# A change to a kernel

A Trainium2 kernel in raw Bass. Each change is traced through the code before it is run; then its result is given, and at the end why.

## The inputs

From the reference program:

~~~python
D_MODEL = 1024
BATCH = 1
SEQ = 2048
DEPTH = 1
CHUNK = 64
Q_BLOCK = 128
D_MIX = D_MODEL
GDN_HEADS = 4
GDN_HEAD_DIM = 128
GDN_WIDTH = GDN_HEADS * GDN_HEAD_DIM
FOX_HEADS = 8
FOX_HEAD_DIM = (D_MIX - GDN_WIDTH) // FOX_HEADS
FOX_WIDTH = FOX_HEADS * FOX_HEAD_DIM
CONV_K = 4
DEEP_ALPHA = (2.0 * DEPTH) ** 0.25
DEEP_BETA = (8.0 * DEPTH) ** -0.25
LN_EPS = 1e-5
NORM_EPS = 1e-6
IN_SIZES = (3 * GDN_WIDTH, GDN_WIDTH, GDN_HEADS, GDN_HEADS,
            FOX_WIDTH, FOX_WIDTH, FOX_WIDTH, FOX_WIDTH, FOX_HEADS)
IN_COLS = sum(IN_SIZES)
kernel_name = "hymba_gdn_fox_deepnorm_layer"
_drawn_inputs = setup_inputs
def setup_inputs(seed: int = 0) -> dict:
    key = jax.random.key(seed)
    ks = jax.random.split(key, 11)
    x = jax.random.normal(ks[0], (BATCH, SEQ, D_MODEL), jnp.float32)
    col_scale = np.concatenate([
        np.ones(2 * GDN_WIDTH), np.full(GDN_WIDTH, DEEP_BETA),
        np.ones(GDN_WIDTH + 2 * GDN_HEADS),
        np.ones(2 * FOX_WIDTH), np.full(FOX_WIDTH, DEEP_BETA),
        np.ones(FOX_WIDTH + FOX_HEADS)]).astype(np.float32)
    w_in = (jax.random.normal(ks[1], (DEPTH, D_MODEL, IN_COLS), jnp.float32)
            * (D_MODEL ** -0.5) * jnp.asarray(col_scale))
    conv_w = jax.random.normal(ks[2], (DEPTH, CONV_K, 3 * GDN_WIDTH), jnp.float32) * (CONV_K ** -0.5)
    a_log = jnp.log(jax.random.uniform(ks[3], (DEPTH, GDN_HEADS), jnp.float32, 1.0, 16.0))
    dt = jnp.exp(jax.random.uniform(ks[4], (DEPTH, GDN_HEADS), jnp.float32,
                                    float(np.log(1e-3)), float(np.log(1e-1))))
    dt_bias = dt + jnp.log(-jnp.expm1(-dt))
    gdn_norm_w = 1.0 + 0.1 * jax.random.normal(ks[5], (DEPTH, GDN_HEAD_DIM), jnp.float32)
    fox_f_bias = jax.random.uniform(ks[6], (DEPTH, FOX_HEADS), jnp.float32, 1.0, 4.0)
    w_out = (jax.random.normal(ks[7], (DEPTH, D_MIX, D_MODEL), jnp.float32)
             * (D_MIX ** -0.5) * DEEP_BETA)
    ln_g = 1.0 + 0.1 * jax.random.normal(ks[8], (DEPTH, D_MODEL), jnp.float32)
    ln_b = 0.1 * jax.random.normal(ks[9], (DEPTH, D_MODEL), jnp.float32)
    return {"x": x, "w_in": w_in, "conv_w": conv_w, "a_log": a_log, "dt_bias": dt_bias,
            "gdn_norm_w": gdn_norm_w, "fox_f_bias": fox_f_bias, "w_out": w_out,
            "ln_g": ln_g, "ln_b": ln_b}
def setup_inputs(seed=0):
    import zlib
    import numpy as np
    out = dict(_drawn_inputs(seed))
    spreads = {}
    factors = {'fox_f_bias': 127.24}
    for name, (base, spread) in spreads.items():
        noise = np.random.default_rng([zlib.crc32(name.encode()), seed]).standard_normal(out[name].shape)
        drawn = base * np.exp(spread * noise) if base else spread * noise
        out[name] = __import__('jax').numpy.asarray(drawn.astype(out[name].dtype))
    for name, factor in factors.items():
        out[name] = (out[name] * factor).astype(out[name].dtype)
    return out
~~~

## The kernel

This version passes the check below. Parts that the changes do not touch are left out, as marked.

~~~python
from contextlib import ExitStack
import numpy as np
import concourse.bass as bass
from concourse import mybir
F32 = mybir.dt.float32
F32R = mybir.dt.float32r
BF16 = mybir.dt.bfloat16
ALU = mybir.AluOpType
ACT = mybir.ActivationFunctionType
AX = mybir.AxisListType
P = 128
SEQ = 2048
D_MODEL = 1024
KT = D_MODEL // P
# ... lines 15 to 17 left out
GH, GD = 4, 128
FH, FD = 8, 64
CONV_K = 4
DEEP_ALPHA = 2.0 ** 0.25
# ... lines 22 to 37 left out
BLOCK = 512
PER = BLOCK // CHUNK
HALF = CHUNK // 2
ARENA = 11276
LATE = 8
XS = 4
ORDER = ([("gate", 0), ("za", 0), ("za", 1)] + [(kind, h) for h in range(GH) for kind in ("v", "k", "q")]
# ... lines 45 to 48 left out
W_OF = {"gate": lambda j: 0, "q": lambda j: 1 + j, "k": lambda j: 5 + j, "v": lambda j: 9 + j, "za": lambda j: 13 + j,
# ... lines 50 to 91 left out
def project(nc, io, scr):
    with ExitStack() as ctx:
        def sb(name, shape, dt=F32):
            return ctx.enter_context(nc.sbuf_tensor(name, shape, dt))
        taken = []
        def sem(name):
            taken.append(nc.alloc_semaphore(name=name))
            return taken[-1]
        def sems(name, n):
            return [sem(f"{name}{i}") for i in range(n)]
# ... lines 102 to 108 left out
        x_hi = sb("x_hi", [P, KT, SEQ], F32R)
        x_lo = sb("x_lo", [P, KT, SEQ], F32R)
        w_raw = sb("w_raw", [P, KT * P])
# ... lines 112 to 137 left out
        early = carve(A, [(f"xs{i}", SEQ) for i in range(XS)])
        xs = [early[f"xs{i}"] for i in range(XS)]
        gate = carve(A, [("y", SEQ), ("mag", SEQ), ("log", SEQ), ("mask", SEQ), ("neg", SEQ), ("sel", P)])
        pre = carve(A, [("u0", 516), ("u1", 516), ("u2", 516), ("res0", BLOCK), ("res1", BLOCK),
                        ("res2", BLOCK), ("sq", BLOCK), ("kn", BLOCK), ("vb", BLOCK), ("kend", BLOCK), ("kT", SEQ),
                        ("DT0", BLOCK), ("DT1", BLOCK), ("DT2", BLOCK), ("DTb", BLOCK),
                        ("grow0", BLOCK), ("grow1", BLOCK), ("brow0", BLOCK), ("brow1", BLOCK)])
# ... lines 145 to 149 left out
        res = [pre[f"res{i}"] for i in range(3)]
# ... lines 151 to 156 left out
        kT = pre["kT"].rearrange("p (b i t) -> p b i t", b=4, t=P)
        N3 = inv["N"].rearrange("p (s c) -> p s c", c=HALF)
        X3 = inv["X"].rearrange("p (c d) -> p c d", d=HALF)
        banks = [ctx.enter_context(nc.psum_tensor(f"bank{i}", [P, BLOCK], F32)) for i in range(8)]
        def four(i):
            return banks[i][:].rearrange("p (i t) -> p i t", t=P)
# ... lines 163 to 168 stand in the diff
             "gate_consts_landed", "gate_consts_set", "pads_set", "sel_zeroed"))
        bank_free = sems("bank_free", 8)
        ring_ready, ring_stored = sems("ring_ready", RING), sems("ring_stored", RING)
        z_tanh = sem("z_tanh")
        (gate_y, gate_mag, gate_exp, gate_ln, gate_log, gate_scaled, gate_mult_ready, scan_mask_set, gate_cum, neg_ready,
         beta_ready, gates_stored, cols_in_psum, cols_ready, gcol_ready, last_in_psum, kdec_arg, decays_ready) = (sem(n) for n in (
# ... lines 175 to 177 left out
        u_ready, tap_ready, conv_step, conv_ready, tanh_ready, res_ready = (
            sem(n) for n in ("u_ready", "tap_ready", "conv_step", "conv_ready", "tanh_ready", "res_ready"))
        (tv_done, vb_ready, sqk_ready, ssk_done, tk_done, kk_ready, rk_ready, kn_ready, tn_done, kT_ready, kend_ready,
         gap_ready, DT_ready, DTb_ready, sqq_ready, ssq_done, gq_done, qe_ready, LT_ready,
         intra_ready) = (sem(n) for n in (
# ... lines 183 to 185 left out
        grow_landed, brow_landed = sems("grow_landed", 2), sems("brow_landed", 2)
        stored = {n: sems(f"stored_{n}", 2) for n in ("vb", "kend", "LT")}
        q_stored = sems("stored_q", 3)
        intra_stored, cols_stored = sems("stored_intra", 3), sem("cols_stored")
        kT_stored = sems("stored_kT", 4)
        inv_landed, X_set, inv_mul, inv_add, XT_turned, inv_stored = (
            sem(n) for n in ("inv_landed", "X_set", "inv_mul", "inv_add", "XT_turned", "inv_stored"))
        feat_of = {"za": ZA_T, "zb": ZB_T, "fv": VB_T}
        RING_OF = {"vb": 0, "kend": 1, "LT": 2}
        def before_overwrite(eng, name, m):
            if m == 0:
                eng.wait_ge(ring_stored[RING_OF[name]], 32)
            if m >= 2:
                eng.wait_ge(stored[name][m % 2], 16 * (m // 2))
        def ring_free(eng, r):
# ... lines 201 to 204 left out
            for name, i in RING_OF.items():
                if r == 2 * RING + i:
                    eng.wait_ge(stored[name][0], 16 * 8)
        def ring_home(s, e):
            kind, j, b = what_of(s)
            cut = slice(b * BLOCK, (b + 1) * BLOCK)
            if kind in feat_of:
                return scr["feat"][feat_of[kind] + j][:, cut]
            return scr[{"fq": "q_", "fk": "k_"}[kind] + ("hi", "lo")[e]][j][:, cut]
        with nc.Block() as block:
# ... lines 215 to 233 stand in the diff
                sp.dma_start(gate_mult[DECAY:DECAY + GH, :], io["a_log"]).then_inc(gate_consts_landed, 16)
                for k in range(4, KT):
                    load_x(k)
                load_w(2)
                sp.dma_start(taps[:], io["taps"]).then_inc(taps_landed, 16)
                sp.dma_start(ident[:], io["ident"]).then_inc(consts_landed, 16)
                sp.dma_start(late[:], io["masks"][:, LATE, :]).then_inc(consts_landed, 16)
                def load_grow(m):
                    h, b = BLOCKS_M[m]
                    cut = slice(b * BLOCK, (b + 1) * BLOCK)
                    if m >= 2:
                        sp.wait_ge(gap_ready, 4 * (m - 1))
                    sp.dma_start(pre[f"grow{m % 2}"], scr["gates"][DECAY + h:DECAY + h + 1, cut].broadcast_to([P, BLOCK]))\
                      .then_inc(grow_landed[m % 2], 16)
                def load_brow(m):
                    h, b = BLOCKS_M[m]
                    cut = slice(b * BLOCK, (b + 1) * BLOCK)
                    if m >= 2:
                        sp.wait_ge(DTb_ready, m - 1)
                    sp.dma_start(pre[f"brow{m % 2}"], scr["gates"][BETA + h:BETA + h + 1, cut].broadcast_to([P, BLOCK]))\
# ... lines 254 to 258 left out
                for s in range(1, END):
                    if s % 4 == 3 and s > 4 and s // 4 + 2 < N_TILES:
                        load_w(s // 4 + 2)
# ... lines 262 to 293 left out
                    if s == INV_FIRST - 2:
                        for i in range(2):
                            for n in ("vb", "kend", "LT"):
                                sp.wait_ge(stored[n][i], 16 * 8)
# ... lines 298 to 303 left out
                        for hf in range(2):
                            cut = slice(hf * HALF, (hf + 1) * HALF)
                            for h in range(GH):
                                at = hf * HALF + h * NCH
                                sp.dma_start(N3[at:at + NCH], scr["g_LT"][:, cut, h, cut]).then_inc(inv_landed, 16)
                    if s == N_SLOTS - 8:
                        sp.wait_ge(XT_turned, 1)
                        for hf in range(2):
                            cut = slice(hf * HALF, (hf + 1) * HALF)
                            for h in range(GH):
                                at = hf * HALF + h * NCH
                                sp.dma_start(scr["g_XT"][:, cut, h, :], N3[at:at + NCH]).then_inc(inv_stored, 16)
# ... lines 316 to 324 left out
            def _(pe):
                def prepass(s, q):
                    for m, (h, b) in enumerate(BLOCKS_M):
                        sv, sk, sq_at = (SLOT_OF[kind, h, b] for kind in CONVS)
                        if q == 1 and s == sv + 2:
                            pe.wait_ge(res_ready, CONV_N[sv] + 1)
# ... lines 331 to 336 left out
                        if q == 1 and s == sk + 2:
# ... lines 338 to 344 left out
                            pe.wait_ge(res_ready, CONV_N[sk] + 1)
# ... lines 346 to 360 left out
                        if q == 0 and s == sq_at + 2:
                            pe.wait_ge(res_ready, CONV_N[sq_at] + 1)
# ... lines 363 to 368 left out
                            for i in range(PER):
                                q_i = res[CONV_N[sq_at] % 3][:, i * P:(i + 1) * P]
# ... lines 371 to 373 left out
                        if q == 1 and s == sq_at + 2:
# ... lines 375 to 378 left out
                            for i in range(PER):
                                mm = pe.matmul(banks[B_SS][:, PER + i:PER + i + 1], sq[:, i, :], ones[:], start=True, stop=True)
                            mm.then_inc(ssq_done, 1)
                def gate_columns(s, q):
                    if s == GATE_T_SLOT and q == 2:
                        pe.wait_ge(beta_ready, 1)
                        pe.wait_ge(consts_landed, 32)
                        for bk in range(4):
                            pe.wait_ge(bank_free[3 + bk], 1)
                            for i in range(4):
                                c = 4 * bk + i
                                mm = pe.transpose(banks[3 + bk][:, i * P:i * P + GATES], logs[0:GATES, c * P:(c + 1) * P],
                                                  ident[0:GATES, 0:GATES])
                            mm.then_inc(cols_in_psum, 1)
                    if s == GATE_T_SLOT + 2 and q == 2:
                        pe.wait_ge(gcol_ready, 2)
# ... lines 395 to 411 stand in the diff
                        if s < N_SLOTS:
                            if b == 0 and k % 4 == 0:
                                pe.wait_ge(w_split, 2 * i + k // 4 + 1)
                            if k == 0:
                                pe.wait_ge(bank_free[bank_of(s)], bank_uses(s))
                            for n, (w, x) in enumerate(((w_hi, x_hi), (w_hi, x_lo), (w_lo, x_hi))):
                                mm = pe.matmul(banks[bank_of(s)][:], w[:, i % 2, k * P:(k + 1) * P],
                                               x[:, k, b * BLOCK:(b + 1) * BLOCK],
                                               start=(k == 0 and n == 0), stop=(k == KT - 1 and n == 2))
                            if k == KT - 1:
                                mm.then_inc(projected, 1)
# ... lines 423 to 426 left out
            def _(pool):
# ... lines 428 to 435 left out
                def split(t):
                    par = t % 2
                    for part in range(2):
                        cut = slice(part * KT * P // 2, (part + 1) * KT * P // 2)
                        pool.wait_ge(w_hi_ready, 2 * t + part + 1)
                        pool.tensor_tensor(w_lo[:, par, cut], w_raw[:, cut], w_hi[:, par, cut].bitcast(F32), ALU.subtract)\
                            .then_inc(w_split, 1)
                split(0)
                split(1)
                pool.wait_ge(x_split, KT)
# ... lines 446 to 449 left out
                for s in range(1, END):
# ... lines 451 to 458 left out
                    for m, (h, b) in enumerate(BLOCKS_M):
# ... lines 460 to 465 left out
                        if s == sq_at + 2:
# ... lines 467 to 469 left out
                            pool.tensor_tensor(DTb[m % 2], DT[m % 3], brow[m % 2], ALU.mult).then_inc(DTb_ready, 1)
                    if s == INV_FIRST - 2:
                        for i in range(2):
                            for n in ("vb", "kend", "LT"):
                                pool.wait_ge(stored[n][i], 16 * 8)
# ... lines 475 to 479 left out
                        pool.wait_ge(ssq_done, 16)
                        pool.memset(inv["X"], 0.0).then_inc(X_set, 1)
                        pool.wait_ge(X_set, 1)
                        pool.memset(inv["X"][:, 0::HALF + 1], 1.0).then_inc(X_set, 1)
            @block.scalar
# ... lines 485 to 498 stand in the diff
                   .then_inc(gate_mult_ready, 1)
                high_part(2)
                act.wait_ge(gate_y, 4)
                act.activation(mag[0:GATES, :], y[0:GATES, :], ACT.Abs).then_inc(gate_mag, 1)
                act.wait_ge(gate_mag, 1)
# ... lines 504 to 511 left out
                def evac(s):
                    kind, j, b = what_of(s)
                    bank = banks[bank_of(s)]
                    r = RING_AT[s]
                    if kind != "gate":
                        act.wait_ge(projected, s + 1)
                    if kind in CONVS:
# ... lines 519 to 530 left out
                        act.wait_ge(res_ready, n)
                        act.activation(acc, bank[:], ACT.Copy, scale=taps[:, TAP_OF[kind] + j, 3:4]).then_inc(tap_ready, 1)
                        if b < 3:
                            if n > 0:
                                act.wait_ge(conv_ready, max(n - 2, 0) if b == 1 else n)
                            act.activation(u[1 + b % 2][:, 1:4], bank[:, BLOCK - 3:], ACT.Copy).then_inc(bank_free[bank_of(s)], 1)
                        else:
                            act.wait_ge(tap_ready, n + 1)
                            act.sem_inc(bank_free[bank_of(s)], 1)
# ... lines 540 to 546 left out
                    elif kind == "fv":
# ... lines 548 to 550 left out
                        act.sem_inc(bank_free[bank_of(s)], 1)
                for s in range(1, END):
# ... lines 553 to 561 left out
                    if s == GATE_T_SLOT + 3:
                        act.wait_ge(last_in_psum, 1)
                        act.activation(flat(elast), banks[6][:, 0:NCH * GH], ACT.Exp).then_inc(decays_ready, 1)
                        act.wait_ge(kdec_arg, 1)
                        act.activation(kdec[:], kdec[:], ACT.Exp).then_inc(decays_ready, 1)
                    for m, (h, b) in enumerate(BLOCKS_M):
                        sk, sq_at = SLOT_OF["k", h, b], SLOT_OF["q", h, b]
                        if s == sk + 2:
                            act.wait_ge(res_ready, CONV_N[sk] + 1)
# ... lines 571 to 574 left out
                            act.activation(flat(sq), res[CONV_N[sk] % 3], ACT.Square).then_inc(sqk_ready, 1)
                        if s == sk + 4:
# ... lines 577 to 580 left out
                            act.activation(flat(kT[:, b]), banks[B_TN][:], ACT.Copy).then_inc(kT_ready, 1)
                        if s == sq_at + 2:
                            act.wait_ge(res_ready, CONV_N[sq_at] + 1)
# ... lines 584 to 586 left out
                            act.activation(flat(sq), res[CONV_N[sq_at] % 3], ACT.Square).then_inc(sqq_ready, 1)
                    if is_conv(s - 1):
                        n = CONV_N[s - 1]
                        act.wait_ge(conv_ready, n + 1)
                        if n >= 3:
# ... lines 592 to 597 left out
                            else:
                                act.wait_ge(gq_done, m + 1)
                                act.wait_ge(q_stored[n % 3], 16 * sum(ORDER[t // 4][0] == "q" and CONV_N[t] % 3 == n % 3
                                                                      for t in CONV_SLOTS[:n]))
                        act.activation(res[n % 3], acc, ACT.Tanh, scale=0.5).then_inc(tanh_ready, 1)
# ... lines 603 to 618 left out
                            before_overwrite(act, "kend", m)
                            for i in range(PER):
                                act.activation(kend[m % 2][:, i, :], kn[:, i, :], ACT.Copy,
                                               scale=kdec[:, PER * b + i, h:h + 1]).then_inc(kend_ready, 1)
                    if s == INV_LAST + 1:
                        act.wait_ge(inv_add, INV_STEPS)
# ... lines 625 to 632 stand in the diff
                dve.wait_ge(x_split, KT)
                dve.memset(mask[0:GATES, :], 1.0).then_inc(scan_mask_set, 1)
                dve.wait_ge(scan_mask_set, 1)
                dve.memset(mask[DECAY:DECAY + GH, :].rearrange("p (c t) -> p c t", t=CHUNK)[:, :, 0:1], 0.0)\
                   .then_inc(scan_mask_set, 1)
                dve.wait_ge(gate_consts_set, 2)
                dve.wait_ge(gate_consts_landed, 48)
                for b in range(4):
                    dve.wait_ge(projected, b + 1)
                    dve.tensor_scalar(y[0:GATES, b * BLOCK:(b + 1) * BLOCK], banks[b][0:GATES, :], gate_bias[:], gate_sign[:],
                                      ALU.add, ALU.mult).then_inc(gate_y, 1)
                    dve.wait_ge(gate_y, b + 1)
                    dve.sem_inc(bank_free[b], 1)
                def gate_logs():
                    dve.wait_ge(gate_ln, 1)
                    dve.scalar_tensor_tensor(mag[0:GATES, :], y[0:GATES, :], 0.0, logs[0:GATES, :], ALU.min, ALU.subtract)\
                       .then_inc(gate_log, 1)
                def gate_scales():
                    dve.wait_ge(gate_log, 1)
                    dve.wait_ge(gate_mult_ready, 1)
                    dve.tensor_scalar(y[0:GATES, :], mag[0:GATES, :], gate_mult[:], None, ALU.mult).then_inc(gate_scaled, 1)
                def gate_scan():
                    dve.wait_ge(gate_scaled, 1)
                    dve.wait_ge(scan_mask_set, 2)
                    dve.tensor_tensor_scan(logs[0:GATES, :], mask[0:GATES, :], y[0:GATES, :], 0.0, ALU.mult, ALU.add)\
                       .then_inc(gate_cum, 1)
                def gate_columns():
                    dve.wait_ge(consts_landed, 32)
                    for bk in range(4):
                        dve.wait_ge(cols_in_psum, bk + 1)
                        src = banks[3 + bk][:].rearrange("p (c r) -> p c r", c=4)
                        cut = slice(4 * bk, 4 * bk + 4)
# ... lines 665 to 667 left out
                        dve.tensor_copy(gcol[:, cut, GH:], src[:, :, DECAY:DECAY + GH]).then_inc(cols_ready, 1)
                def gate_products():
                    dve.wait_ge(gcol_ready, 1)
                    dve.tensor_tensor(bexp, gexp, qe, ALU.mult).then_inc(gcol_ready, 1)
                def gate_decays():
                    dve.wait_ge(last_in_psum, 1)
                    dve.wait_ge(decays_ready, 1)
                    dve.tensor_tensor(kdec[:], banks[6][:, 0:NCH * GH].rearrange("p (c h) -> p c h", h=GH), gcol[:, :, GH:],
                                      ALU.subtract).then_inc(kdec_arg, 1)
                def z_product(s):
# ... lines 678 to 683 left out
                    dve.sem_inc(bank_free[bank_of(s)], 1)
                def low_part(s):
# ... lines 686 to 693 left out
                    dve.sem_inc(bank_free[bank_of(s)], 1)
# ... lines 695 to 710 left out
                def conv_end(s):
# ... lines 712 to 714 left out
                    dve.scalar_tensor_tensor(res[n % 3], res[n % 3], 1.0, acc, ALU.add, ALU.mult).then_inc(res_ready, 1)
                def before_conv(s):
                    for m, (h, b) in enumerate(BLOCKS_M):
                        sv, sk, sq_at = (SLOT_OF[kind, h, b] for kind in CONVS)
                        cut = slice(PER * b, PER * (b + 1))
                        if s == sv + 3:
                            dve.wait_ge(tv_done, m + 1)
                            before_overwrite(dve, "vb", m)
                            dve.tensor_tensor(vb[m % 2], four(B_VG), wide(gcol[:, cut, h], P), ALU.mult).then_inc(vb_ready, 1)
# ... lines 724 to 730 left out
                        if s == sq_at + 3:
                            dve.wait_ge(ssq_done, m + 1)
                            dve.tensor_scalar(qe[:, cut, h], banks[B_SS][:, PER:2 * PER], GD * NORM_EPS, 4 * GD * NORM_EPS ** 2,
                                              ALU.mult, ALU.add).then_inc(qe_ready, 1)
                def after_conv(s):
                    for m, (h, b) in enumerate(BLOCKS_M):
                        if s == SLOT_OF["k", h, b] + 2:
# ... lines 738 to 740 left out
                            dve.tensor_scalar(kk[:], banks[B_SS][:, 0:PER], 4 * NORM_EPS, None, ALU.add).then_inc(kk_ready, 1)
                        if s == SLOT_OF["q", h, b] + 2:
                            dve.wait_ge(gq_done, m + 1)
                            dve.wait_ge(DTb_ready, m + 1)
                            dve.scalar_tensor_tensor(DTb[m % 2], four(B_VG), -1.0, DTb[m % 2], ALU.mult, ALU.mult).then_inc(LT_ready, 1)
                            dve.tensor_tensor(DT[m % 3], four(B_KC), DT[m % 3], ALU.mult).then_inc(intra_ready, 1)
                def inverse(j):
                    rows, cols = INV_STEPS - j, j + 1
                    step = inv["tmp"][:, 0:rows * cols].rearrange("p (c d) -> p c d", d=cols)
# ... lines 750 to 754 left out
                    dve.tensor_tensor(step, N3[:, j, j + 1:].unsqueeze(2).broadcast_to([P, rows, cols]),
                                      X3[:, j:j + 1, 0:cols].broadcast_to([P, rows, cols]), ALU.mult).then_inc(inv_mul, 1)
                    dve.wait_ge(inv_mul, j + 1)
                    below = X3[:, j + 1:, 0:cols]
                    dve.tensor_tensor(below, below, step, ALU.add).then_inc(inv_add, 1)
# ... lines 760 to 802 left out
def first_unit(G):
    return UNITS.index((G // NB, G % NB, 0))
def last_unit(G):
    return first_unit(G) + 4 * (G % NB) + 3
def aux_items():
    at = {}
    def put(s, item):
        at.setdefault(max(s, -1), []).append(item)
    def slot_of(n):
        if n < 4:
            return -1
        if n < 12:
            return (n - 4) // 3
        if n < 24:
            return 3 + (n - 12) // 2
        return 9 + (n - 24) * 10 // 16 if n < 40 else n - LEAD
    for i in range(4):
        for b in range(4):
            put(2 * PER_HEAD * i - 36 + 5 * b if i else (-1, 2, 8, 18)[b], ("v", i, b))
    n = 0
    for G in range(N_GROUPS):
        g = G % NB
        for a in range(4):
# ... lines 826 to 832 stand in the diff
AUX_AT = aux_items()
AUX_AT[-1].sort(key=lambda item: ("max", "row", "v").index(item[0]))
AUX = [x for s in sorted(AUX_AT) for x in AUX_AT[s]]
AUX_INDEX = {x: n for n, x in enumerate(AUX)}
ROW_SLOT = {item[1]: s for s in AUX_AT for item in AUX_AT[s] if item[0] == "row"}
def unit(s):
# ... lines 839 to 841 left out
    return h, g, kb, off, d >= 0, slice(0 if d == 3 else P, 2 * P)
def mix(nc, io, scr):
    with ExitStack() as ctx:
        def sb(name, shape, dt=F32):
            return ctx.enter_context(nc.sbuf_tensor("m_" + name, shape, dt))
        def bank(name):
            return ctx.enter_context(nc.psum_tensor("m_" + name, [P, 512], F32))
        def sem(name):
            return ctx.enter_context(nc.semaphore("m_" + name))
        def sems(name, n):
            return [sem(f"{name}{i}") for i in range(n)]
# ... lines 853 to 890 left out
        S, R2, vn, o, osq, on = (sb(n, [P, GH, P]) for n in ("S", "R2", "vn", "o", "osq", "on"))
# ... lines 892 to 897 left out
        (consts_landed, forget_landed, cols_in_psum, fcol_ready, max_rows_set, q_rows_set, ones_set, consts_split,
         K_rows_set, ident_landed) = (sem(n) for n in (
             "consts_landed", "forget_landed", "cols_in_psum", "fcol_ready", "max_rows_set", "q_rows_set", "ones_set",
             "consts_split", "K_rows_set", "ident_landed"))
        K1_landed, K2_landed, Q_landed = sems("K1_landed", 2), sems("K2_landed", 2), sems("Q_landed", 4)
        QM_landed, zb_landed, yb_stored = sems("QM_landed", 2), sems("zb_landed", 2), sems("yb_stored", 2)
        (v_landed, aux_ready, aux_used, v_hi_ready, v_ready, mcol_ready, max_diag_ready, row_ready,
         scores_ready, p_ready, p_hi_ready, p_lo_ready, pv_done, den_ready, rcol_ready, rec_diag_ready, gated_ready,
         yb_ready) = (sem(n) for n in (
# ... lines 907 to 909 left out
        keep_landed, norm_landed, half_w_ready, S_zeroed, XT_zeroed, causal_ready = (sem(n) for n in (
            "keep_landed", "norm_landed", "half_w_ready", "S_zeroed", "XT_zeroed", "causal_ready"))
        chunk_landed, za_landed, ya_stored = sems("chunk_landed", 2), sems("za_landed", 2), sems("ya_stored", 2)
        (e1_done, T1_ready, e2_done, XT_ready, ks_done, R2_ready, vn_done, vn_ready, intra_masked, qs_done, qs_ready, o_done,
         o_ready, d_done, S_ready, osq_ready, so_sum, so_ready, ro_ready, on_ready, ty_done, ya_ready) = (sem(n) for n in (
# ... lines 915 to 925 left out
        with nc.Block() as block:
            @block.sync
            def _(sp):
# ... lines 929 to 934 left out
                def cut(G):
# ... lines 936 to 1014 left out
            def _(pe):
# ... lines 1016 to 1053 left out
                def scores(s):
                    h, g, kb, off, diagonal, cut = unit(s)
# ... lines 1056 to 1151 left out
            def _(act):
# ... lines 1153 to 1155 left out
                def chain(item, n):
# ... lines 1157 to 1165 left out
                    elif item == "QS":
# ... lines 1167 to 1170 left out
                        for h in range(GH):
                            last = act.activation(o[:, h, :], rb4[:, h, :], ACT.Copy, scale=gexp[:, n, h:h + 1])
# ... lines 1173 to 1246 left out
            def _(dve):
# ... lines 1248 to 1258 left out
                def do_aux(item):
# ... lines 1260 to 1264 left out
                    if kind == "v":
                        i, blk = what
                        cut = slice(blk * 4, blk * 4 + 4)
# ... lines 1268 to 1304 left out
                    else:
# ... lines 1306 to 1312 left out
                        dve.sem_inc(aux_used, 1)
                def finish(h, g):
# ... lines 1315 to 1321 left out
                    dve.tensor_tensor(gated[G % 2][:], pv[G % 2][0:FD, :], zb[G % 2][:], ALU.mult).then_inc(gated_ready, 1)
                def chain(item, n):
                    t = R[n % 2]
                    if item == "KS":
                        if n == 0:
                            dve.wait_ge(keep_landed, 16)
                            dve.wait_ge(norm_landed, 16)
                            dve.tensor_scalar(half_w[:], norm_w[:], 0.5, None, ALU.mult).then_inc(half_w_ready, 1)
                        dve.wait_ge(ks_done, n + 1)
                        for h in range(GH):
                            last = dve.scalar_tensor_tensor(R2[:, h, :], rb4[:, h, :], bexp[:, n, h:h + 1], t["vb"][:, h, :],
                                                            ALU.mult, ALU.add)
                        last.then_inc(R2_ready, 1)
                    elif item == "O":
                        dve.wait_ge(o_done, n + 1)
                        dve.tensor_tensor(o[:], rb4, o[:], ALU.add).then_inc(o_ready, 1)
                    elif item == "D":
                        dve.wait_ge(d_done, n + 1)
                        for h in range(GH):
                            last = dve.scalar_tensor_tensor(S[:, h, :], S[:, h, :], elast[:, n, h:h + 1], rb4[:, h, :],
                                                            ALU.mult, ALU.add)
                        last.then_inc(S_ready, 1)
                    elif item == "TY":
# ... lines 1345 to 1347 left out
                        dve.scalar_tensor_tensor(t["za"][:], rb4, half_w[:], t["za"][:], ALU.mult, ALU.mult).then_inc(ya_ready, 1)
                def sums(n):
# ... lines 1350 to 1353 left out
                    dve.scalar_tensor_tensor(so[:], so[:], 1.0 / GD, qe[:, n, :], ALU.mult, ALU.add).then_inc(so_ready, 1)
                def normed(n):
                    dve.wait_ge(ro_ready, n + 1)
                    done(dve, ty_done, n - 1)
                    dve.tensor_tensor(on[:], o[:], wide(ro[:], P), ALU.mult).then_inc(on_ready, 1)
                for item in AUX_AT[-1]:
                    if item[0] == "row":
                        dve.wait_ge(cols_in_psum, 1)
                        dve.tensor_scalar(fcol[:].rearrange("p h c -> p c h"), st[0][:, 0:NCH * FH].rearrange("p (c h) -> p c h", h=FH),
                                          -1.0, None, ALU.mult).then_inc(fcol_ready, 1)
                    do_aux(item)
                for s in range(END_SLOT + 1):
# ... lines 1366 to 1371 left out
                    for at, step in ((3, sums), (5, normed)):
                        item, n = CHUNK_AT.get(s - at, (None, 0))
                        if item == "O":
                            step(n)
def project_out(nc, io, scr, out):
    TILES = SEQ // P
    WIDE = 4
    with ExitStack() as ctx:
        def sb(name, shape, dt=F32):
            return ctx.enter_context(nc.sbuf_tensor("o_" + name, shape, dt))
        def sem(name):
            return ctx.enter_context(nc.semaphore("o_" + name))
        def sems(name, n):
            return [sem(f"{name}{i}") for i in range(n)]
        w_raw = [sb(f"w_raw{i}", [P, D_MODEL]) for i in range(KT)]
        w_hi = sb("w_hi", [P, KT, D_MODEL], F32R)
        w_lo = sb("w_lo", [P, KT, D_MODEL], F32R)
        ln_g, ln_b = sb("ln_g", [P, D_MODEL]), sb("ln_b", [P, D_MODEL])
        y = [sb(f"y{i}", [P, KT, P]) for i in range(2)]
        y_hi = [sb(f"y_hi{i}", [P, KT, P], F32R) for i in range(WIDE)]
        y_lo = [sb(f"y_lo{i}", [P, KT, P], F32R) for i in range(WIDE)]
        x = [sb(f"x{i}", [P, D_MODEL]) for i in range(2)]
        h = [sb(f"h{i}", [P, D_MODEL]) for i in range(2)]
        scaled = [sb(f"scaled{i}", [P, D_MODEL]) for i in range(2)]
        res = [sb(f"res{i}", [P, D_MODEL]) for i in range(2)]
        stats = sb("stats", [P, 2, 6])
        mv = sb("mv", [P, 2])
        rstd0, rstd = sb("rstd0", [P, 1]), sb("rstd", [P, 1])
        half = sb("half", [P, 1])
# ... lines 1401 to 1409 stand in the diff
        with nc.Block() as block:
            @block.sync
            def _(sp):
                def load_y(t):
                    if t >= 2:
                        sp.wait_ge(y_lo_ready, t - 1)
                    sp.dma_start(y[t % 2][:], mixed[t]).then_inc(y_landed[t % 2], 16)
                def load_x(t):
                    if t >= 2:
                        sp.wait_ge(h_ready, t - 1)
# ... lines 1420 to 1426 stand in the diff
                load_y(2)
                sp.dma_start(w_raw[3][:], io["w_out"][3]).then_inc(w_landed[3], 16)
                load_y(3)
                for k in (5, 7):
                    sp.dma_start(w_raw[k][:], io["w_out"][k]).then_inc(w_landed[k], 16)
                load_x(0)
                load_x(1)
                for t in range(4, TILES):
                    load_y(t)
                    load_x(t - 2)
                    if t >= 5:
                        store(t - 5)
                for t in range(TILES - 5, TILES):
                    if TILES > t + 3 >= TILES - 2:
# ... lines 1441 to 1466 stand in the diff
                    if k == KT - 1:
                        mm.then_inc(summed, 1)
                for k in range(KT):
                    pe.wait_ge(w_split, k + 1)
                    for t in range(WIDE):
                        if k == 0:
                            pe.wait_ge(y_lo_ready, t + 1)
                        step(t, k)
# ... lines 1475 to 1482 stand in the diff
                    act.dma_start(w_raw[k][:], io["w_out"][k]).then_inc(w_landed[k], 16)
                act.dma_start(ln_g[:], io["ln_g"].broadcast_to([P, D_MODEL])).then_inc(ln_landed, 16)
                act.dma_start(ln_b[:], io["ln_b"].broadcast_to([P, D_MODEL])).then_inc(ln_landed, 16)
                def high_y(t):
                    act.wait_ge(y_landed[t % 2], 16 * (t // 2 + 1))
                    if t >= WIDE:
                        act.wait_ge(summed, t - WIDE + 1)
                        act.wait_ge(y_lo_ready, t - WIDE + 1)
                    act.activation(y_hi[t % WIDE][:], y[t % 2][:], ACT.Copy).then_inc(y_hi_ready, 1)
                def high_w(k):
                    act.wait_ge(w_landed[k], 16)
                    act.activation(w_hi[:, k, :], w_raw[k][:], ACT.Copy).then_inc(w_hi_ready, 1)
                high_y(0)
                high_w(0)
                high_y(1)
                high_w(1)
                high_y(2)
                high_y(3)
                for k in range(2, KT):
# ... lines 1502 to 1507 stand in the diff
                    dve.wait_ge(y_hi_ready, t + 1)
                    if t >= WIDE:
                        dve.wait_ge(summed, t - WIDE + 1)
                    dve.tensor_tensor(y_lo[t % WIDE][:], y[t % 2][:], y_hi[t % WIDE][:].bitcast(F32), ALU.subtract)\
                       .then_inc(y_lo_ready, 1)
                def low_w(k):
                    dve.wait_ge(w_hi_ready, k + 1)
                    dve.tensor_tensor(w_lo[:, k, :], w_raw[k][:], w_hi[:, k, :].bitcast(F32), ALU.subtract)\
                       .then_inc(w_split, 1)
                low_y(0)
                low_w(0)
                low_y(1)
                low_w(1)
                low_y(2)
                low_y(3)
                for k in range(2, KT):
# ... lines 1524 to 1565 stand in the diff
    scr = {
        "feat": scratch("feat", (N_FEAT, P, SEQ)),
        "gates": scratch("gates", (GATES, SEQ)),
        "neg_cum": scratch("neg_cum", (FH, SEQ)),
        "mixT": scratch("mixT", (KT, P, SEQ)),
    }
    for n in ("q_hi", "q_lo", "k_hi", "k_lo"):
        scr[n] = scratch(n, (4, P, SEQ))
    project(nc, io, scr)
    mix(nc, io, scr)
    project_out(nc, io, scr, out)
def tiles_of(w, columns):
    return w[:, columns].reshape(KT, P, P).transpose(1, 0, 2).reshape(P, KT * P)
# ... lines 1579 to 1585 left out
def kernel(x, w_in, conv_w, a_log, dt_bias, gdn_norm_w, fox_f_bias, w_out, ln_g, ln_b):
# ... lines 1587 to 1592 left out
    gates = np.zeros((D_MODEL, P), w.dtype)
# ... lines 1594 to 1617 left out
    io = {n: nc.dram_tensor("in_" + n, a.shape, F32, kind="ExternalInput").ap() for n, a in arrays.items()}
# ... lines 1619 to 1622 left out
~~~

## The check

Each version is built for the chip and then run in the instruction-level simulator with its race detector on. The run must end, and the outputs must be finite and agree with the reference within bounds. A version can fail by a data race, a semaphore race, a deadlock, NaN or inf, wrong values, a read of memory that it has not written, or a refusal by the build. The simulator fills memory that was never written with NaN and refuses most reads of bytes that still belong to an earlier tile.

## Change 1, to the kernel above

~~~diff
--- before.py
+++ after.py
@@ -163,6 +163,7 @@
         acc = banks[7][:]
         B_VG, B_KC, B_SS, B_TN = 3, 4, 5, 6
         x_landed, w_landed = sems("x_landed", XS), sem("w_landed")
+        x0_split, x0_hi_ready = sem("x0_split"), sem("x0_hi_ready")
         (x_hi_ready, x_split, w_hi_ready, w_split, projected, taps_landed, consts_landed, gate_consts_landed,
          gate_consts_set, pads_set, sel_zeroed) = (sem(n) for n in (
              "x_hi_ready", "x_split", "w_hi_ready", "w_split", "projected", "taps_landed", "consts_landed",
@@ -215,19 +216,21 @@
             @block.sync
             def _(sp):
                 def load_w(t):
-                    if t > 0:
-                        sp.wait_ge(w_split, 2 * t)
+                    sp.wait_ge(w_split, 2 * t)
                     sp.dma_start(w_raw[:], io["w"][W_OF[ORDER[t][0]](ORDER[t][1])]).then_inc(w_landed, 16)
                 def load_x(k):
                     if k >= XS:
                         sp.wait_ge(x_split, k - XS + 1)
                     sp.dma_start(xs[k % XS], io["xT"][k]).then_inc(x_landed[k % XS], 16)
-                load_w(0)
-                load_x(0)
-                load_x(1)
-                load_w(1)
-                load_x(2)
-                load_x(3)
+                first_w = io["w"][W_OF[ORDER[0][0]](ORDER[0][1])]
+                middle = KT * P // 2
+                sp.dma_start(w_raw[:, 0:middle], first_w[:, 0:middle]).then_inc(w_landed, 16)
+                for b in range(4):
+                    cut = slice(b * BLOCK, (b + 1) * BLOCK)
+                    sp.dma_start(xs[0][:, cut], io["xT"][0][:, cut]).then_inc(x_landed[0], 16)
+                sp.dma_start(w_raw[:, middle:], first_w[:, middle:]).then_inc(w_landed, 16)
+                for k in range(1, XS):
+                    load_x(k)
                 sp.wait_ge(gate_consts_set, 2)
                 sp.dma_start(gate_bias[DECAY:DECAY + GH, :], io["dt_bias"]).then_inc(gate_consts_landed, 16)
                 sp.dma_start(gate_bias[FORGET:FORGET + FH, :], io["f_bias"]).then_inc(gate_consts_landed, 16)
@@ -395,17 +398,19 @@
                         pe.wait_ge(sel_zeroed, 2)
                         pe.matmul(banks[6][:, 0:NCH * GH].rearrange("p (c h) -> p c h", h=GH), sel,
                                   gcol[:, :, GH:], start=True, stop=True).then_inc(last_in_psum, 1)
-                for k in range(KT):
-                    pe.wait_ge(x_split, k + 1)
-                    for t in range(2):
-                        if k % 4 == 0:
-                            pe.wait_ge(w_split, 2 * t + k // 4 + 1)
+                for k, t in [(0, 0), (1, 0), (0, 1), (1, 1)] + [(k, t) for k in range(2, KT) for t in range(2)]:
+                    if k > 0:
+                        pe.wait_ge(x_split, k + 1)
+                    if k % 4 == 0:
+                        pe.wait_ge(w_split, 2 * t + k // 4 + 1)
+                    for b in range(4):
+                        if k == 0 and t == 0:
+                            pe.wait_ge(x0_split, b + 1)
                         for n, (w, x) in enumerate(((w_hi, x_hi), (w_hi, x_lo), (w_lo, x_hi))):
-                            for b in range(4):
-                                mm = pe.matmul(banks[4 * t + b][:], w[:, t, k * P:(k + 1) * P], x[:, k, b * BLOCK:(b + 1) * BLOCK],
-                                               start=(k == 0 and n == 0), stop=(k == KT - 1 and n == 2))
-                                if k == KT - 1 and n == 2:
-                                    mm.then_inc(projected, 1)
+                            mm = pe.matmul(banks[4 * t + b][:], w[:, t, k * P:(k + 1) * P], x[:, k, b * BLOCK:(b + 1) * BLOCK],
+                                           start=(k == 0 and n == 0), stop=(k == KT - 1 and n == 2))
+                        if k == KT - 1:
+                            mm.then_inc(projected, 1)
                 for s in range(FIRST, END):
                     i, b = divmod(s, 4)
                     for k in range(KT):
@@ -485,14 +490,16 @@
             def _(act):
                 def high_part(t):
                     par = t % 2
-                    act.wait_ge(w_landed, 16 * (t + 1))
                     if t >= 2:
                         act.wait_ge(projected, 4 * (t - 1))
                         act.wait_ge(w_split, 2 * (t - 1))
                     for part in range(2):
+                        act.wait_ge(w_landed, 16 * (t + 2 if t else part + 1))
                         cut = slice(part * KT * P // 2, (part + 1) * KT * P // 2)
                         act.activation(w_hi[:, par, cut], w_raw[:, cut], ACT.Copy).then_inc(w_hi_ready, 1)
                 high_part(0)
+                act.wait_ge(w_split, 2)
+                act.dma_start(w_raw[:], io["w"][W_OF[ORDER[1][0]](ORDER[1][1])]).then_inc(w_landed, 16)
                 high_part(1)
                 act.wait_ge(gate_consts_landed, 48)
                 act.activation(gate_mult[DECAY:DECAY + GH, :], gate_mult[DECAY:DECAY + GH, :], ACT.Exp)\
@@ -625,8 +632,17 @@
                         act.activation(N3, X3.rearrange("p c d -> p d c"), ACT.Copy).then_inc(XT_turned, 1)
             @block.vector
             def _(dve):
-                for k in range(KT):
-                    dve.wait_ge(x_landed[k % XS], 16 * (k // XS + 1))
+                for b in range(4):
+                    cut = slice(b * BLOCK, (b + 1) * BLOCK)
+                    dve.wait_ge(x_landed[0], 16 * (b + 1))
+                    dve.tensor_copy(x_hi[:, 0, cut], xs[0][:, cut]).then_inc(x0_hi_ready, 1)
+                    dve.wait_ge(x0_hi_ready, b + 1)
+                    dve.tensor_tensor(x_lo[:, 0, cut], xs[0][:, cut], x_hi[:, 0, cut].bitcast(F32), ALU.subtract).then_inc(x0_split, 1)
+                dve.wait_ge(x0_split, 4)
+                dve.sem_inc(x_hi_ready, 1)
+                dve.sem_inc(x_split, 1)
+                for k in range(1, KT):
+                    dve.wait_ge(x_landed[k % XS], 16 * (k // XS + 1 + (3 if k == XS else 0)))
                     dve.tensor_copy(x_hi[:, k, :], xs[k % XS]).then_inc(x_hi_ready, 1)
                     dve.wait_ge(x_hi_ready, k + 1)
                     dve.tensor_tensor(x_lo[:, k, :], xs[k % XS], x_hi[:, k, :].bitcast(F32), ALU.subtract).then_inc(x_split, 1)
@@ -826,7 +842,7 @@
             for kb4 in range(g + 1):
                 put(slot_of(n), ("max", G, a, kb4))
                 n += 1
-        put(slot_of(n - 1) + 1 if G else -1, ("row", G))
+        put(min(slot_of(n - 1) + 2, first_unit(G) - 1) if G else -1, ("row", G))
         put(last_unit(G) + LAG + SUM_AFTER, ("sum", G))
         put(last_unit(G) + LAG + SCALE_AFTER, ("scale", G))
     return at
@@ -1401,9 +1417,9 @@
         banks = [ctx.enter_context(nc.psum_tensor(f"o_bank{i}", [P, D_MODEL], F32)) for i in range(WIDE)]
         w_landed, y_landed, x_landed, stored = sems("w_landed", KT), sems("y_landed", 2), sems("x_landed", 2), sems("stored", 2)
         (w_hi_ready, w_split, ln_landed, half_set, y_hi_ready, y_lo_ready, summed, h_ready, stats_ready, mv_ready, var_ready,
-         rstd_ready, normed, scaled_ready, res_ready) = (sem(n) for n in (
+         rstd_ready, centered, res_ready) = (sem(n) for n in (
              "w_hi_ready", "w_split", "ln_landed", "half_set", "y_hi_ready", "y_lo_ready", "summed", "h_ready", "stats_ready",
-             "mv_ready", "var_ready", "rstd_ready", "normed", "scaled_ready", "res_ready"))
+             "mv_ready", "var_ready", "rstd_ready", "centered", "res_ready"))
         mixed = scr["mixT"].rearrange("k p (n t) -> n p k t", t=P)
         x_rows = io["x"].rearrange("(n t) d -> n t d", t=P)
         out_rows = out.rearrange("(n t) d -> n t d", t=P)
@@ -1420,7 +1436,8 @@
                     sp.dma_start(x[t % 2][:], x_rows[t]).then_inc(x_landed[t % 2], 16)
                 def store(t):
                     sp.wait_ge(res_ready, t + 1)
-                    sp.dma_start(out_rows[t], res[t % 2][:]).then_inc(stored[t % 2], 16)
+                    cut = slice(0, 512 if t == TILES - 1 else D_MODEL)
+                    sp.dma_start(out_rows[t][:, cut], res[t % 2][:, cut]).then_inc(stored[t % 2], 16)
                 load_y(0)
                 load_y(1)
                 sp.dma_start(w_raw[1][:], io["w_out"][1]).then_inc(w_landed[1], 16)
@@ -1441,26 +1458,21 @@
                         load_x(t + 3)
                     store(t)
                 for i in range(2):
-                    sp.wait_ge(stored[i], 16 * TILES // 2)
+                    sp.wait_ge(stored[i], 16 * (TILES // 2 + i))
             @block.gpsimd
             def _(pool):
                 pool.memset(half[:], -0.5).then_inc(half_set, 1)
                 pool.wait_ge(half_set, 1)
-                pool.wait_ge(ln_landed, 32)
                 for t in range(TILES):
                     pool.wait_ge(var_ready, t + 1)
                     if t > 0:
-                        pool.wait_ge(normed, t)
+                        pool.wait_ge(res_ready, t)
                     pool.tensor_tensor(rstd[:], rstd0[:], half[:], ALU.pow).then_inc(rstd_ready, 1)
-                    pool.wait_ge(normed, t + 1)
-                    if t >= 2:
-                        pool.wait_ge(res_ready, t - 1)
-                    pool.tensor_tensor(scaled[t % 2][:], h[t % 2][:], ln_g[:], ALU.mult).then_inc(scaled_ready, 1)
             @block.tensor
             def _(pe):
-                def step(t, k):
+                def step(t, k, columns=(0, 1)):
                     for n, (a, b) in enumerate(((y_hi, w_hi), (y_hi, w_lo), (y_lo, w_hi))):
-                        for c in range(D_MODEL // 512):
+                        for c in columns:
                             cut = slice(c * 512, (c + 1) * 512)
                             mm = pe.matmul(banks[t % WIDE][:, cut], a[t % WIDE][:, k, :], b[:, k, cut],
                                            start=(k == 0 and n == 0), stop=(k == KT - 1 and n == 2))
@@ -1475,8 +1487,9 @@
                 for t in range(WIDE, TILES):
                     pe.wait_ge(y_lo_ready, t + 1)
                     pe.wait_ge(h_ready, t - WIDE + 1)
-                    for k in range(KT):
-                        step(t, k)
+                    for columns in ((0,), (1,)) if t == TILES - 1 else ((0, 1),):
+                        for k in range(KT):
+                            step(t, k, columns)
             @block.scalar
             def _(act):
                 for k in (0, 2, 4, 6):
@@ -1502,6 +1515,8 @@
                     high_w(k)
                 for t in range(WIDE, TILES):
                     high_y(t)
+                act.wait_ge(res_ready, TILES + 1)
+                act.dma_start(out_rows[TILES - 1][:, 512:], res[(TILES - 1) % 2][:, 512:]).then_inc(stored[(TILES - 1) % 2], 16)
             @block.vector
             def _(dve):
                 def low_y(t):
@@ -1524,42 +1539,50 @@
                     low_w(k)
                 def norm(t):
                     dve.wait_ge(x_landed[t % 2], 16 * (t // 2 + 1))
-                    dve.wait_ge(summed, t + 1)
                     if t >= 2:
-                        dve.wait_ge(scaled_ready, t - 1)
-                    dve.scalar_tensor_tensor(h[t % 2][:], x[t % 2][:], DEEP_ALPHA, banks[t % WIDE][:], ALU.mult, ALU.add)\
-                       .then_inc(h_ready, 1)
-                    dve.wait_ge(h_ready, t + 1)
-                    if t > 0:
-                        dve.wait_ge(mv_ready, t)
-                    dve.bn_stats(stats[:, 0, :], h[t % 2][:, 0:512])
-                    dve.bn_stats(stats[:, 1, :], h[t % 2][:, 512:]).then_inc(stats_ready, 1)
+                        dve.wait_ge(centered, t - 1)
+                    parts = 2 if t == TILES - 1 else 1
+                    for i in range(parts):
+                        cut = slice(i * 512, (i + 1) * 512) if parts == 2 else slice(0, D_MODEL)
+                        dve.wait_ge(summed, t + 1 + i)
+                        dve.scalar_tensor_tensor(h[t % 2][:, cut], x[t % 2][:, cut], DEEP_ALPHA, banks[t % WIDE][:, cut],
+                                                 ALU.mult, ALU.add).then_inc(h_ready, 1)
+                        dve.wait_ge(h_ready, t + 1 + i)
+                        if t > 0:
+                            dve.wait_ge(mv_ready, t)
+                        for c in range(2 * i // parts, 2 * (i + 1) // parts):
+                            last = dve.bn_stats(stats[:, c, :], h[t % 2][:, c * 512:(c + 1) * 512])
+                    last.then_inc(stats_ready, 1)
                     dve.wait_ge(stats_ready, t + 1)
                     if t > 0:
-                        dve.wait_ge(normed, t)
+                        dve.wait_ge(centered, t)
                     dve.bn_aggr(mv[:], stats[:]).then_inc(mv_ready, 1)
                     dve.wait_ge(mv_ready, t + 1)
                     if t > 0:
                         dve.wait_ge(rstd_ready, t)
                     dve.tensor_scalar(rstd0[:], mv[:, 1:2], LN_EPS, None, ALU.add).then_inc(var_ready, 1)
+                def center(t):
+                    if t >= 2:
+                        dve.wait_ge(res_ready, t - 1)
+                    dve.scalar_tensor_tensor(scaled[t % 2][:], h[t % 2][:], mv[:, 0:1], ln_g[:], ALU.subtract, ALU.mult)\
+                       .then_inc(centered, 1)
                 def finish(t):
+                    dve.wait_ge(centered, t + 1)
                     dve.wait_ge(rstd_ready, t + 1)
-                    dve.tensor_scalar(h[t % 2][:], h[t % 2][:], mv[:, 0:1], rstd[:], ALU.subtract, ALU.mult)\
-                       .then_inc(normed, 1)
-                def shifted(t):
-                    dve.wait_ge(scaled_ready, t + 1)
                     if t >= 2:
                         dve.wait_ge(stored[t % 2], 16 * (t // 2))
-                    dve.tensor_tensor(res[t % 2][:], scaled[t % 2][:], ln_b[:], ALU.add).then_inc(res_ready, 1)
+                    parts = 2 if t == TILES - 1 else 1
+                    for i in range(parts):
+                        cut = slice(i * 512, (i + 1) * 512) if parts == 2 else slice(0, D_MODEL)
+                        dve.scalar_tensor_tensor(res[t % 2][:, cut], scaled[t % 2][:, cut], rstd[:], ln_b[:, cut], ALU.mult, ALU.add)\
+                           .then_inc(res_ready, 1)
                 dve.wait_ge(ln_landed, 32)
                 for t in range(TILES):
                     norm(t)
+                    center(t)
                     if t + WIDE < TILES:
                         low_y(t + WIDE)
                     finish(t)
-                    if t > 0:
-                        shifted(t - 1)
-                shifted(TILES - 1)
 def build(nc, io, out):
     def scratch(name, shape, dt=F32):
         return nc.dram_tensor("dram_" + name, shape, dt).ap()
~~~

### Trace

1. Hunks in order.
- Semaphores `x0_split`, `x0_hi_ready` are added in `project`.
- SP: `load_w(0)` becomes two half loads of `w_raw` on `w_landed`. `load_x(0)` becomes four 512-column loads of `xs[0]`, all on `x_landed[0]`. `load_w(1)` leaves SP.
- PE: the opening loop over (k, t) is reordered, with b outside n. It covers banks 0 to 7, `x0_split`, `x_split`, `w_split` and `projected`.
- ACT: `high_part` waits per half, and ACT issues weight load 1.
- DVE: x tile 0 is split in four pieces. The `x_landed` count for k = 4 is raised by 3.
- `aux_items`: the "row" item moves.
- `project_out`: `normed`, `scaled_ready` give way to `centered`. The last tile is handled in two column halves on PE, DVE and the stores. Pool keeps only the power.

2. `w_landed` totals. Half 0 gives 16, half 1 gives 32, the ACT-issued load 1 gives 48, and load 2 gives 64. `act.wait_ge(w_landed, 16 * (t + 2 if t else part + 1))` asks 16 and 32 at t=0, 48 at t=1, and 64 at t=2. The totals match.

3. Does the moved load 1 deadlock? ACT runs `high_part(0)`, which gives `w_hi_ready` 2. Pool `split(0)` gives `w_split` 2, and ACT passes `act.wait_ge(w_split, 2)` and issues. `high_part(1)` waits 48, `split(1)` gives 4, and SP `load_w(2)` waits 4. There is no cycle. `w_raw` is free at that point, since both subtractions by Pool are complete and each of them followed the ACT read of its half.

4. What does `w_landed >= 16` prove at t=0, part 0? SP issues `w_raw[:, 0:middle]` with +16, four x pieces, then `w_raw[:, middle:]` with +16. No wait stands between any of them, so both weight DMAs can be in flight on one semaphore. The Trainium skill's DMA page says the 16 is made of separate +1 writes from engines that finish independently, and that a wait on such a shared count can pass before the earlier DMA has fully landed. Engines 0 to 14 finishing half 0 plus one engine finishing half 1 reach 16 while half 0 still misses engine 15. ACT then reads `w_raw[:, 0:512]` in `high_part(0)`. Nothing else guards that read. The wait can be met by increments of two different DMAs.

5. The same question for `x_landed[0]`. Four DMAs into `xs[0][:, cut]` are issued back to back, each +16. DVE executes `dve.wait_ge(x_landed[0], 16 * (b + 1))` for b = 0, 1, 2, 3, that is 16, 32, 48, 64. At 16, increments of pieces 1, 2 or 3 can stand in for a missing engine of piece 0, and DVE copies `xs[0][:, 0:512]` at once. At 32 and 48 the same holds. Only the wait for 64 is a full count of everything issued. Could the common SP queue repair this? The same page says completion is not FIFO per issuing engine and that nothing orders DMAs across the 16 engines. It does not.

6. Is the before version free of this pattern in the printed lines? `load_w(t)` waited `w_split >= 2t`, so the earlier weight load was consumed before the next one. `x_landed[k % XS]` had one load outstanding, since `load_x(k)` waits `x_split`. Shared counters such as `consts_landed` (waited at 32) and `gate_consts_landed` (waited at 48) are waited at the full total. The partial waits on concurrent loads are new.

7. Remaining counts in `project`. After `x0_split` 4, DVE adds one each to `x_hi_ready` and `x_split`. For k=1, `x_hi_ready` 2 is awaited and reached. `load_x(4)` waits `x_split` 1, and its landing gives 64+16 = 80. The wait for k=4 is 16*(1+1+3) = 80. Only one load is outstanding there, so it closes.

8. PE order is (0,0), (1,0), (0,1), (1,1), then k=2 with t=0, 1, and so on to k=7. At (0,0), `w_split` 1 and `x0_split` b+1 cover the reads. (0,1) needs `w_split` 3, available by step 3. It skips the x wait, but `x_split` 2 was passed at (1,0). At k=4 the waits are `w_split` 2 and 4. Each bank gets `start` once, at k=0 n=0, and its stop at k=7 n=2. `projected` rises 1 to 4 for banks 0 to 3, then 5 to 8, as before.

9. The "row" item moves to `min(slot_of(n - 1) + 2, first_unit(G) - 1)`. Its own max items are put earlier, so within an equal slot it follows them. The value of `LEAD` and the row consumers are left out, so this hunk closes only that far.

10. `project_out`, last tile t=15. PE runs column 0 over all k, then column 1, so `summed` reaches 16 and 17. `norm(15)` waits 16 then 17. Each column half of [P, 1024] fp32 is 2 KiB, its own bank, so DVE reading the first does not collide with PE writing the second. `last.then_inc(stats_ready, 1)` follows the second `bn_stats` in both forms, giving 16.

11. Reuse of the small buffers. `mv` is rewritten after `centered` t, `rstd0` after `rstd_ready` t, and `rstd` after `res_ready` t. `h[t%2]` is rewritten after `centered` t-1, and `scaled[t%2]` after `res_ready` t-1. For t=2 that is `centered` 1 and `res_ready` 1, from tile 0. Pool no longer reads `ln_g`; DVE reads it after `ln_landed` 32. All operands are two tensors plus [P,1] scalars, legal on VectorE. No wait cycle appears: `center(t)` precedes `finish(t)`, and Pool needs only `var_ready` and `res_ready` t.

12. Last stores. `res_ready` is 16 after the first half and 17 after the second. SP stores 0:512 after 16 and ACT stores 512: after 17. `stored[1]` ends at 16*9 = 144, and the final wait 16*(8+1) = 144 is the full total. The last partial wait, 16*7 = 112 in `finish(15)`, precedes both of these stores. This closes, in contrast to steps 4 and 5.

13. Weighing. Counts and cycles close, and the output stage is ordered. The fault met first is in the opening loads: partial waits on `w_landed` and on `x_landed[0]` while several DMAs in flight increment the same semaphore. The associated data reads would be unordered too, but the root is a wait that different increments can meet. The forecast is a semaphore race at these waits. The remaining doubt is whether the detector treats loads of one queue as landing in order.

Verdict before the run: it fails with a semaphore race (chance of passing: 15 in 100).

### Result

The version failed with a semaphore race.

~~~text
SemaphoreRace: Activation (I-5111) waits for semaphore $104 w_landed >= 16, which can be met by SP (I-52) (incremented it to 16) and also by SP (I-57) (incremented it to 32): on hardware the wait may pass after either.
~~~

## Trying a fix

Steps 4 and 5 already found this. ACT's wait `w_landed >= 16` can be met by SP I-52, the first half of `w_raw` (to 16), or by I-57, the second half (to 32), both in flight. The waits on `x_landed[0]` repeat the slip. Each overlapping load needs its own semaphore.

~~~diff
--- before.py
+++ after.py
@@ -165,4 +165,5 @@
         x_landed, w_landed = sems("x_landed", XS), sem("w_landed")
         x0_split, x0_hi_ready = sem("x0_split"), sem("x0_hi_ready")
+        x0_landed, w_rest_landed = [x_landed[0]] + sems("x0_landed", 3), sem("w_rest_landed")
         (x_hi_ready, x_split, w_hi_ready, w_split, projected, taps_landed, consts_landed, gate_consts_landed,
          gate_consts_set, pads_set, sel_zeroed) = (sem(n) for n in (
@@ -228,6 +229,6 @@
                 for b in range(4):
                     cut = slice(b * BLOCK, (b + 1) * BLOCK)
-                    sp.dma_start(xs[0][:, cut], io["xT"][0][:, cut]).then_inc(x_landed[0], 16)
-                sp.dma_start(w_raw[:, middle:], first_w[:, middle:]).then_inc(w_landed, 16)
+                    sp.dma_start(xs[0][:, cut], io["xT"][0][:, cut]).then_inc(x0_landed[b], 16)
+                sp.dma_start(w_raw[:, middle:], first_w[:, middle:]).then_inc(w_rest_landed, 16)
                 for k in range(1, XS):
                     load_x(k)
@@ -494,6 +495,8 @@
                         act.wait_ge(projected, 4 * (t - 1))
                         act.wait_ge(w_split, 2 * (t - 1))
+                    act.wait_ge(w_landed, 16 * (t + 1))
                     for part in range(2):
-                        act.wait_ge(w_landed, 16 * (t + 2 if t else part + 1))
+                        if t == 0 and part == 1:
+                            act.wait_ge(w_rest_landed, 16)
                         cut = slice(part * KT * P // 2, (part + 1) * KT * P // 2)
                         act.activation(w_hi[:, par, cut], w_raw[:, cut], ACT.Copy).then_inc(w_hi_ready, 1)
@@ -635,5 +638,5 @@
                 for b in range(4):
                     cut = slice(b * BLOCK, (b + 1) * BLOCK)
-                    dve.wait_ge(x_landed[0], 16 * (b + 1))
+                    dve.wait_ge(x0_landed[b], 16)
                     dve.tensor_copy(x_hi[:, 0, cut], xs[0][:, cut]).then_inc(x0_hi_ready, 1)
                     dve.wait_ge(x0_hi_ready, b + 1)
@@ -643,5 +646,5 @@
                 dve.sem_inc(x_split, 1)
                 for k in range(1, KT):
-                    dve.wait_ge(x_landed[k % XS], 16 * (k // XS + 1 + (3 if k == XS else 0)))
+                    dve.wait_ge(x_landed[k % XS], 16 * (k // XS + 1))
                     dve.tensor_copy(x_hi[:, k, :], xs[k % XS]).then_inc(x_hi_ready, 1)
                     dve.wait_ge(x_hi_ready, k + 1)
~~~

Each opening piece now has a semaphore of its own, so 16 means that its bytes have landed. `w_landed` reaches 16, 32 and 48 for loads 0, 1 and 2, each issued after the previous wait, and `x_landed[0]` reaches 32 at k = 4. Four more semaphores are taken, which likely fit. A second fault may have been hidden, chiefly in the moved "row" item, whose consumers are left out. The printed output stage traces clean. Chance of passing: 82 in 100.

The patched version passed the check.

The pass bears out the forecast: both counts close, and no second fault showed (simulator only, the patched version was not run on a chip). The patch cures the fault, keeps every piece in flight and gives up no overlap. That the semaphores fit is no longer a guess. The `x_landed[0]` repair and the moved "row" item were not run alone, so neither is proven separately. The printed lines show no further place to mend.

## Why change 1 failed

The deciding rule is in the Trainium skill's DMA page: the engines of a DMA finish independently and each posts +1, so a partial wait on a semaphore shared by DMAs in flight proves no single one of them landed. A chip could therefore copy stale bytes of `w_raw`; not run. Before the change, `load_w` waited `w_split` for t > 0 and `load_x` waited `x_split` for k >= XS.

The trace in hindsight. The forecast was right and for the right cause. Steps 4 and 5 decided it, and both hold.

Step 11 is false in "All operands are two tensors plus [P,1] scalars": `norm` passes the immediate `DEEP_ALPHA`, and `dve.tensor_scalar(rstd0[:], mv[:, 1:2], LN_EPS, ...)` has one tensor and an immediate. The slip changes nothing in the verdict.

The result settles the doubt in step 13: the detector does not treat loads of one queue as landing in order. The message does not name the waits of step 5, and the patched version mends them as well. Step 9 rested partly on left-out lines (`LEAD`, the row consumers); the patched version keeps that hunk and passes.

To carry over. When one load is cut into pieces so that compute can start early, check every wait below the full total on a semaphore that several DMAs in flight increment. A piece that is waited for while others, issued with no wait between them, are in flight needs a semaphore that none of those others increments. Loads in flight together may share one that is waited at its full total, as `gate_consts_landed` is at 48, so "Each overlapping load needs its own semaphore" in the fix is stricter than the rule. Later counts on the old semaphore must be recounted.
